# A change to a kernel

A Trainium2 kernel in Tile for eight cores. Each change is traced through the code before it is run; then its result is given, and at the end why.

## The inputs

From the reference program:

~~~python
D_MODEL = 2048
BATCH = 1
SEQ = 256
DEPTH = 1
GRID_W = 64
HEAD_DIM = 128
N_HEADS = D_MODEL // HEAD_DIM
N_HEADS_NA = N_HEADS // 4
N_HEADS_DIL = N_HEADS - N_HEADS_NA
W_NA = N_HEADS_NA * HEAD_DIM
W_DIL = N_HEADS_DIL * HEAD_DIM
NA_ROWS = 8
NA_COLS = 16
NA_QCOLS = 16
NA_KCOLS = NA_QCOLS + NA_COLS
DIL_PAIRS = ((128, 1), (512, 4), (2048, 16))
D_FF = 5632
PLE_DIM = 256
ROPE_THETA = 10000.0
EPS = 1e-6
NEG = -1e30
kernel_name = "hymba_style_na_dilated_macaron_encoder"
_drawn_inputs = setup_float32
def setup_float32(seed: int = 0) -> dict:
    key = jax.random.key(0)
    ks = jax.random.split(key, 24)
    D = D_MODEL
    f32 = jnp.float32
    def nrm(k, shape, scale):
        return jax.random.normal(k, shape, f32) * scale
    def gain(k):
        return 1.0 + 0.05 * jax.random.normal(k, (DEPTH, D), f32)
    return {
        "x": nrm(ks[0], (BATCH, SEQ, D), 1.0),
        "p": nrm(ks[1], (DEPTH, BATCH, SEQ, PLE_DIM), 1.0),
        "ffn1_pre_g": gain(ks[2]),
        "ffn1_w_gate": nrm(ks[3], (DEPTH, D, D_FF), D ** -0.5),
        "ffn1_w_up": nrm(ks[4], (DEPTH, D, D_FF), D ** -0.5),
        "ffn1_w_down": nrm(ks[5], (DEPTH, D_FF, D), D_FF ** -0.5),
        "ffn1_post_g": gain(ks[6]),
        "mix_pre_g": gain(ks[7]),
        "w_qkv": nrm(ks[8], (DEPTH, D, 3 * D), D ** -0.5),
        "na_rpb": nrm(ks[9], (DEPTH, N_HEADS_NA, 2 * NA_ROWS - 1, 2 * NA_COLS - 1), 0.1),
        "out_g": gain(ks[10]),
        "w_o": nrm(ks[11], (DEPTH, D, D), D ** -0.5),
        "mix_post_g": gain(ks[12]),
        "ffn2_pre_g": gain(ks[13]),
        "ffn2_w_gate": nrm(ks[14], (DEPTH, D, D_FF), D ** -0.5),
        "ffn2_w_up": nrm(ks[15], (DEPTH, D, D_FF), D ** -0.5),
        "ffn2_w_down": nrm(ks[16], (DEPTH, D_FF, D), D_FF ** -0.5),
        "ffn2_post_g": gain(ks[17]),
        "ple_pre_g": gain(ks[18]),
        "w_ple_gate": nrm(ks[19], (DEPTH, D, D), D ** -0.5),
        "w_ple_proj": nrm(ks[20], (DEPTH, PLE_DIM, D), PLE_DIM ** -0.5),
        "ple_post_g": gain(ks[21]),
    }
def setup_float32(seed=0):
    import zlib
    import numpy as np
    out = dict(_drawn_inputs(seed))
    spreads = {}
    factors = {'ffn2_pre_g': 2.84, 'ffn2_post_g': 4.12, 'ple_pre_g': 18.896, 'ple_post_g': 3.03}
    for name, (base, spread) in spreads.items():
        noise = np.random.default_rng([zlib.crc32(name.encode()), seed]).standard_normal(out[name].shape)
        drawn = base * np.exp(spread * noise) if base else spread * noise
        out[name] = __import__('jax').numpy.asarray(drawn.astype(out[name].dtype))
    for name, factor in factors.items():
        out[name] = (out[name] * factor).astype(out[name].dtype)
    return out
def setup_inputs():
    return {k: jnp.asarray(v).astype(jnp.bfloat16) for k, v in setup_float32(0).items()}
~~~

## The kernel

This version passes the check below. Parts that the changes do not touch are left out, as marked.

~~~python
import ml_dtypes
import numpy as np
import concourse.bass as bass
from concourse import mybir
BF = mybir.dt.bfloat16
F32 = mybir.dt.float32
U16 = mybir.dt.uint16
ACT = mybir.ActivationFunctionType
ALU = mybir.AluOpType
GR = [list(range(8))]
AX = ("core_a", "core_b", "hbm")
D, FF, SEQ, HD = 2048, 704, 256, 128
EPS = 1e-6
def input_shard_spec():
    col3, row3 = (None, None, AX), (None, AX, None)
    return {
        "ffn1_w_gate": col3,
        "ffn1_w_up": col3,
        "ffn1_w_down": row3,
        "ffn2_w_gate": col3,
        "ffn2_w_up": col3,
        "ffn2_w_down": row3,
# ... lines 23 to 52 left out
def _bf_tables():
    out = np.zeros((128, 272), np.float32)
    out[:, :128] = np.eye(128)
    out[:, 128:256] = 1.0
    out[:, 256:272] = np.tile(np.eye(16), (8, 1))
    j = np.zeros((2, 128, 128))
    for a in range(2):
        for i in range(64):
            j[0, a * 64 + i, a * 64 + 63 - i] = -1.0
    return out.astype(ml_dtypes.bfloat16), j.reshape(256, 128).astype(ml_dtypes.bfloat16)
def kernel(tc, ins, outs):
# ... lines 64 to 71 left out
    E = mybir.EngineType
# ... lines 73 to 77 left out
    ):
        def ps(shape=(128, 512), dt=F32, tag="A"):
            return psum.tile(list(shape), dt, tag=tag, name="ps" + tag, bufs=6 if tag == "A" else 2)
        def sb(shape, dt, name, tag=None):
            return pool.tile(shape, dt, name=name, tag=tag or name)
        def wk(shape, dt, tag, bufs=2):
            return work.tile(list(shape), dt, tag=tag, name=tag, bufs=bufs)
        def load(dst, src, gate=None):
            d = nc.sync.dma_start(out=dst, in_=src)
            if gate is not None:
                tc.add_manual_dep(
                    d.ins,
                    gate.ins.name,
                    mybir.DependencyInfo(mybir.DependencyClass.Sync, mybir.DependencyReason.DATA),
                    reason="keep the DMA queues free for the exchange",
                )
            return d
# ... lines 95 to 107 left out
        def warm(n, p=None):
            p = ps()[:] if p is None else p
            for _ in range(n):
                nc.tensor.matmul(
                    p, lhsT=h1[:, 0, 0:128], rhs=h1[:, 0:2, :].rearrange("p a b -> p (a b)")[:, 0 : p.shape[-1]], start=True, stop=True,
                    skip_group_check=True,
                )
        xs = sb([128, 2, D], BF, "xs", "S1")
        gall = sb([98, 128], BF, "gall")
        def load_x(hf, c0, c1):
            load(xs[:, hf, c0:c1], ins["x"][0][128 * hf : 128 * hf + 128, c0:c1])
# ... lines 119 to 122 left out
        def gu_src(i):
            return (
                ins[f"ffn{i + 1}_w_gate"][0].rearrange("(k p) f -> p k f", p=128),
                ins[f"ffn{i + 1}_w_up"][0].rearrange("(k p) f -> p k f", p=128),
            )
        wg, wu = gu_src(0)
        def load_gu1(k0, k1):
            load(wgu[0][:, k0:k1, 0:704], wg[:, k0:k1, :])
            load(wgu[0][:, k0:k1, 768:1408], wu[:, k0:k1, 0:640])
        def load_mix(k0, k1):
            load(wgu[0][:, k0:k1, 704:768], wu[:, k0:k1, 640:704])
# ... lines 134 to 147 left out
        def load_gain(i):
            load(gall[16 * i : 16 * i + 16, :], ins[gnames[i]][0].rearrange("(a p) -> a p", p=128))
# ... lines 150 to 152 left out
        def load_dn(i, c, gate=None):
            w = ins[f"ffn{i + 1}_w_down"][0]
            cs = slice(512 * c, 512 * c + 512)
            load(wdn[i][:, 0:5, cs], w[0:640, cs].rearrange("(k p) f -> p k f", p=128), gate)
            if c == 0:
                tails = w[640:704, :].rearrange("p (a b f) -> b p a f", a=2, b=2)
                for b in range(2):
                    load(wdt[64 * b : 64 * b + 64], tails[b], gate)
# ... lines 161 to 169 left out
        def load_wq(i, base, gate=None, ks=(0, 8), n=8):
            off = nc.sync.snap(pid * 256 + var * (1024 * (i + 1)) + base, min_val=0, max_val=6144 - 256)
            for a in ks:
                load(
                    wq[i][:, a : a + n],
                    ins["w_qkv"][0].rearrange("(k p) f -> p k f", p=128)[:, a : a + n, bass.ds(off, 256)],
                    gate,
                )
# ... lines 178 to 183 left out
        def load_rp():
            for qr in range(4):
                hf, r = qr // 2, qr % 2
                for e in range(2):
                    src = bass.AP(
                        ins["na_rpb"].tensor if hasattr(ins["na_rpb"], "tensor") else ins["na_rpb"],
                        e * 465 + (7 - qr) * 31 + 15 - 63,
                        [[1, 64], [31, 4], [1, 64]],
                    )
                    load(rp[64 * r : 64 * r + 64, hf, e], src)
# ... lines 194 to 200 left out
        def gain():
            gp = ps((128, 16), BF, "B")
            nc.tensor.transpose(gp[:], g0[:], bt[0:16, 0:16])
            nc.vector.tensor_copy(g0T[:], gp[:])
        def x_sq(hf, c):
            cs = slice(512, 2048) if c else slice(0, 512)
            nc.scalar.activation(jks[:, hf, cs], xs[:, hf, cs], ACT.Square, accum_out=ssx[:, hf, c : c + 1])
        def x_in(hf, d4, step=2, hook=lambda: None):
            tk = slice(128 * hf, 128 * hf + 128)
            tp = ps((128, 4, 128), BF, "B")
            for i in range(4):
                dt = d4 * 4 + i
                nc.tensor.transpose(tp[:, i, :], xs[:, hf, 128 * dt : 128 * dt + 128], ident)
            hook()
            for i in range(0, 4, step):
                dt = d4 * 4 + i
                nc.vector.tensor_tensor(
                    u0[:, dt : dt + step, tk], tp[:, i : i + step], g0T[:, dt : dt + step].unsqueeze(2).to_broadcast([128, step, 128]), ALU.mult
                )
        def x_rstd():
            sx, lnx = wk([128, 2], F32, "ssb"), wk([128, 2], F32, "lnx")
            nc.vector.tensor_tensor(sx[:], ssx[:, :, 0], ssx[:, :, 1], ALU.add)
            nc.scalar.activation(lnx[:], sx[:], ACT.Ln, bias=eps[:], scale=1.0 / D)
            nc.scalar.activation(rx[:], lnx[:], ACT.Exp, scale=-0.5)
        def x_bc():
            hi, lo = wk([128, 2, 128], BF, "sil", 4), wk([128, 2, 128], BF, "sil", 4)
            p = ps((128, 2, 128), F32, "B")
            for hf in range(2):
                nc.vector.tensor_scalar(hi[:, hf, :], ident, rx[:, hf : hf + 1], None, ALU.mult)
                nc.vector.scalar_tensor_tensor(lo[:, hf, :], ident, rx[:, hf : hf + 1], hi[:, hf, :], ALU.mult, ALU.subtract)
            nc.tensor.matmul(p[:], lhsT=ones, rhs=hi[:], start=True, stop=False)
            nc.tensor.matmul(p[:], lhsT=ones, rhs=lo[:], start=False, stop=True)
            nc.vector.tensor_copy(rb[:], p[:])
# ... lines 234 to 242 left out
        with tc.collective(replica_groups=GR, shared_outs=shared, sems=27) as cc:
# ... lines 244 to 259 left out
            def gu_lhs(i, j, m, k):
                c = 640 if j == 5 else 768 * m + 128 * j
                return wgu[i][:, k, c : c + 128]
            def evac(c, dst, src, r=None):
                if c % 2:
                    return nc.scalar.activation(dst, src, ACT.Copy, scale=1.0 if r is None else r)
                if r is not None:
                    return nc.vector.tensor_scalar(dst, src, r, None, ALU.mult)
                return nc.vector.tensor_copy(dst, src)
# ... lines 269 to 304 left out
            def a2a(i, hf, c0, c1, pair=False):
                cs = slice(c0, c1)
                send(rsr[i][hf][:, cs], parts[0][:, hf, cs], pair=("a", i, hf) if pair else None, rearrange="R (S t) d -> S (R t) d")
            def ag(i, hf, n, src):
                send(uag[i][hf][:, n], src.rearrange("p a b -> p (a b)"), pair=(i, hf) if (i, hf) in ((1, 1), (2, 0)) else None, repeat="R p f -> S p R f")
            def bc_tok(g):
                return g.unsqueeze(2).to_broadcast([128, 16, 16])
            def bc_dt(r):
                return r.unsqueeze(1).to_broadcast([128, 16, 16])
            def rstd(p):
                ln, r = wk([128, 16], F32, "ln"), wk([128, 16], F32, "rstd")
                nc.scalar.activation(ln[:], p, ACT.Ln, bias=eps[:], scale=1.0 / D)
                nc.scalar.activation(r[:], ln[:], ACT.Exp, scale=-0.5)
                return r
            def rstd_dve(p, fill=lambda: None, rows=128, cols=16):
                x, t, r = (wk([128, 16], F32, n)[0:rows, 0:cols] for n in ("ln", "nt", "rstd"))
                I32 = mybir.dt.int32
# ... lines 322 to 333 left out
            def bcast_d(r):
                hi, lo = wk([128, 128], BF, "sil", 4), wk([128, 128], BF, "sil", 4)
                nc.vector.tensor_scalar(hi[:], ident, r, None, ALU.mult)
                nc.vector.scalar_tensor_tensor(lo[:], ident, r, hi[:], ALU.mult, ALU.subtract)
                return hi, lo
            def bcast_p(hl_):
                p = ps((128, 128), F32, "B")
                nc.tensor.matmul(p[:], lhsT=ones, rhs=hl_[0][:], start=True, stop=False)
                nc.tensor.matmul(p[:], lhsT=ones, rhs=hl_[1][:], start=False, stop=True)
                return p
            def rope_k(hf, p):
                tk = slice(128 * hf, 128 * hf + 128)
                nc.vector.tensor_tensor(tb[:, :, tk], tb[:, :, tk], p[:].unsqueeze(1).to_broadcast([128, 2, 128]), ALU.mult)
            def rope_q(hf):
                tk = slice(128 * hf, 128 * hf + 128)
                nc.vector.tensor_scalar(tq[:, :, tk], tb[:, :, tk], -(HD**-0.5), None, ALU.mult)
            class Boundary:
                def __init__(s, i, hf):
                    s.i, s.hf = i, hf
                    s.late = (i, hf) in sag
                    s.hidden = (i, hf) in ((1, 1), (2, 0))
                    s.quick = (i, hf) in ((0, 1), (1, 0))
                    s.rd = None
                def red(s, sq):
                    s.rd = wk([128, 16], F32, "red")
                    nc.vector.tensor_reduce(s.rd[:], sq[:].rearrange("p a t -> p t a"), mybir.AxisListType.X, ALU.add)
                def red1(s):
                    s.red(s.sq)
                def red2(s):
                    s.red(s.sq2)
                def ssum(s, dst, sq, column=False):
                    if s.hidden or s.rd is not None:
                        if column:
                            nc.tensor.matmul(dst, lhsT=s.rd[:], rhs=ones32[:, 0:1], start=True, stop=True, skip_group_check=True)
                        else:
                            nc.tensor.matmul(dst, lhsT=ones32[:], rhs=s.rd[:], start=True, stop=True, skip_group_check=True)
                        return
                    for dt in range(16):
                        nc.tensor.matmul(
                            dst, lhsT=sq[:, dt, :] if column else ones, rhs=ones[:, 0:1] if column else sq[:, dt, :],
                            start=dt == 0, stop=dt == 15, skip_group_check=True,
                        )
                def R(s, hook=None):
                    i, hf = s.i, s.hf
                    s.p = ps((128, 256), F32, "B")
                    s.fp = s.p[:].rearrange("p (a t) -> p a t", a=16)
                    for dt in range(16):
                        if dt == 8 and hook is not None:
                            hook()
                        nc.tensor.matmul(s.fp[:, dt, :], lhsT=rsr[i][hf][:, 128 * dt : 128 * dt + 128], rhs=sel, start=True, stop=True)
                    s.sq = wk([128, 16, 16], BF, "sq", 4)
                    nc.scalar.activation(s.sq[:], s.fp, ACT.Square)
                    s.fg = wk([128, 16, 16], F32, "fg", 2)
                    if s.quick:
                        s.fgg, s.hg = wk([128, 16, 16], F32, "fgg", 1), wk([128, 16, 16], F32, "hg", 2)
                        nc.vector.tensor_tensor(s.hg[:], hT[:, hf], bc_tok(gpre[i]), ALU.mult)
                    z = nc.vector.tensor_tensor(s.fg[:], s.fp, bc_tok(gpost[i]), ALU.mult)
                    if s.quick:
                        nc.vector.tensor_tensor(s.fgg[:], s.fg[:], bc_tok(gpre[i]), ALU.mult)
                    return z
                def N1m(s):
                    s.q = ps((128, 32), F32, "B")
                    s.ssum(s.q[:, 0:16], s.sq)
                def N1(s, hook=None, fill=None):
                    s.N1m()
                    return s.N1r(hook, fill)
                def N1r(s, hook=None, fill=None, mid=None):
                    i, hf = s.i, s.hf
                    p1 = s.q[:, 0:16]
                    r = rstd(p1)[:] if fill is None and not s.hidden else rstd_dve(p1, fill or (lambda: None))
                    if hook is not None:
                        hook()
                    def rr(n):
                        return r.unsqueeze(1).to_broadcast([128, n, 16])
# ... lines 408 to 444 left out
                    nc.vector.tensor_tensor(s.hg[:], hT[:, hf], bc_tok(gpre[i]), ALU.mult)
                def N2m(s):
                    if s.late:
                        s.ssum(s.q[0:16, 16:17], s.sq2, True)
                    else:
                        s.ssum(s.q[:, 16:32], s.sq2)
                def N2(s):
                    s.N2m()
                    return s.N2r()
                def N2r(s, fill=lambda: None):
                    i, hf = s.i, s.hf
                    if not s.late:
# ... lines 457 to 476 left out
                def Xp(s, a):
                    i, hf = s.i, s.hf
                    if a == 0:
                        utc[i][hf] = sb([128, 16, 128], BF, f"utc{i}{hf}", f"utc{hf}")
                    n, o = a // 8, a % 8
                    nc.vector.tensor_copy(
                        utc[i][hf][:, a : a + 4, :].rearrange("p a (r t) -> p a r t", r=8),
                        uag[i][hf][:, n].rearrange("p r (a t) -> p a r t", a=8)[:, o : o + 4],
                    )
                def X(s):
                    for a in range(0, 16, 4):
                        s.Xp(a)
            B = [[Boundary(i, hf) for hf in range(2)] for i in range(3)]
            def us_(i, hf, dt):
                return uag[i][hf][:, dt // 8].rearrange("p r (a t) -> p a r t", a=8)[:, dt % 8]
            def ut(i, hf, dt):
                return utc[i][hf][:, dt, :]
            acc = [[ps((128, 2, 2, 128)) for _ in range(3)] for _ in range(2)]
            def ffn1(hf, k0, k1, hook=None, at=(), ms=(0, 1)):
                for j in range(6):
                    for m in ms:
                        if j == 5 and m:
                            continue
                        for k in range(k0, k1):
                            nc.tensor.matmul(
                                acc[hf][j // 2][:, j % 2, m, :], lhsT=gu_lhs(0, j, m, k), rhs=u0[:, k, 128 * hf : 128 * hf + 128],
                                start=k == 0 and m == 0 and j % 2 == 0, stop=k == 15, skip_group_check=True,
                            )
                    if j in at:
                        hook[at.index(j)]()
# ... lines 507 to 522 left out
            def am1_gd(hf, t):
                gr[t] = wk([128, 2, 128], F32, "f1", 5)
                nc.vector.tensor_tensor(gr[t][:], acc[hf][t][:, :, 0, :], rb[:, hf].unsqueeze(1).to_broadcast([128, 2, 128]), ALU.mult)
            def am1_ga(hf, t):
                sl[t] = wk([128, 2, 128], BF, "sil", 4)
                if t < 2:
                    nc.scalar.activation(sl[t][:], gr[t][:], ACT.Silu)
                else:
                    nc.scalar.activation(sl[t][:, 0], gr[t][:, 0], ACT.Silu)
                    nc.scalar.activation(sl[t][64:128, 1], gr[t][0:64, 1], ACT.Silu)
            def am1_g(hf, t):
                am1_gd(hf, t)
                am1_ga(hf, t)
            def am1_h(hf, t):
                tk = slice(128 * hf, 128 * hf + 128)
                if t < 2:
                    nc.vector.tensor_tensor(h1[:, 2 * t : 2 * t + 2, tk], acc[hf][t][:, :, 1, :], sl[t][:], ALU.mult)
                else:
                    nc.vector.tensor_tensor(h1[:, 4, tk], acc[hf][2][:, 0, 1, :], sl[t][:, 0], ALU.mult)
                    for b in range(2):
                        nc.vector.tensor_tensor(h1[64 * b : 64 * b + 64, 5, tk], acc[hf][2][64:128, 1, 0, :], sl[t][64:128, 1], ALU.mult)
# ... lines 544 to 574 left out
            gps = ps((128, 98), BF, "B")
# ... lines 576 to 586 left out
            xop = ps((128, 16, 32), BF, "B")
# ... lines 588 to 599 left out
            def fill():
                if todo:
                    todo.pop(0)()
            def first():
                am1_gd(1, 0)
                am1_ga(1, 0)
            def late():
                am1_gd(1, 1)
                am1_ga(1, 1)
                am1_h(1, 0)
# ... lines 610 to 619 left out
            def n2x():
                B[0][0].N2()
                B[0][0].Xp(0)
                B[0][0].Xp(4)
# ... lines 624 to 633 left out
            def ple_mm(hf, p):
                for c in range(2):
                    nc.tensor.matmul(
                        p, lhsT=pT[:, c, 128 * hf : 128 * hf + 128], rhs=wpp[:, c, :], start=c == 0, stop=c == 1, skip_group_check=True
                    )
# ... lines 639 to 641 left out
            def load_gu2(w, m, c0, c1, ks, n, gate=None):
                for a in ks:
                    load(wgu[1][:, a : a + n, 768 * m + c0 : 768 * m + c1], w[:, a : a + n, c0:c1], gate)
                    gate = None
# ... lines 646 to 648 left out
            vt = sb([128, 2, 256], BF, "vt")
            def qk_mm(m, hf, e, p, hooks={}):
                for k in range(16):
                    if k in hooks:
                        hooks[k]()
                    nc.tensor.matmul(p[:, e, :], lhsT=wq[m][:, k, 128 * e : 128 * e + 128], rhs=ut(0, hf, k), start=k == 0, stop=k == 15)
            def rope(m, hf, p, later=False):
                tk = slice(128 * hf, 128 * hf + 128)
                ct, st = (tb[:, 0, tk], tb[:, 1, tk]) if m else (tq[:, 0, tk], tq[:, 1, tk])
                if m and hf:
                    ra, rb = kab[:, 0], kab[:, 1]
                else:
                    ra, rb = (wk([128, 2, 128], F32, "f1", 5)[:] for _ in range(2))
                def m1(eng=nc.vector):
                    eng.tensor_tensor(ra, p[:], ct.unsqueeze(1).to_broadcast([128, 2, 128]), ALU.mult)
                def m2(a, eng=nc.vector):
                    lo, hi = (0, 64) if a == 0 else (64, 0)
                    eng.tensor_tensor(rb[lo : lo + 64], p[hi : hi + 64], st[hi : hi + 64].unsqueeze(1).to_broadcast([64, 2, 128]), ALU.mult)
                def add(eng=nc.vector):
                    eng.tensor_tensor(qk[m][:, :, tk], ra, rb, ALU.add)
                if later:
                    return m1, m2, add
                m1()
                m2(0)
                m2(1)
                return add
            def v_mm(hf, hooks={}, k0=0, k1=16, p=None):
                p = p or ps((128, 256))
                for k in range(k0, k1):
                    if k in hooks:
                        hooks[k]()
                    nc.tensor.matmul(p[:], lhsT=ut(0, hf, k), rhs=wq[2][:, k, :], start=k == 0, stop=k == 15)
                if k1 == 16:
                    nc.scalar.activation(vt[:, hf, :], p[:], ACT.Copy, scale=sag[0, hf][:].bitcast(F32))
                return p
            def bias_mm(hf, es=(0, 1)):
                t = []
                for e in es:
                    p = ps((128, 256))
                    nc.tensor.matmul(p[:], lhsT=flip[:], rhs=rp[:, hf, e].rearrange("p a b -> p (a b)"), start=True, stop=False, skip_group_check=True)
                    nc.tensor.matmul(p[:], lhsT=ident, rhs=hl[:, hf], start=False, stop=False, skip_group_check=True)
                    t.append(p)
                return t
            ot = []
            class Attention:
                def __init__(s, hf):
                    s.hf, s.tk, s.pe = hf, slice(128 * hf, 128 * hf + 128), {}
                def Sm(s):
                    for e in range(2):
                        for rhs, ks in ((qk[1][:, e, 0:128], slice(0, 128)), (kab[:, 0, e], slice(128, 256)), (kab[:, 1, e], slice(128, 256))):
                            nc.tensor.matmul(s.sc[e][:, ks], lhsT=qk[0][:, e, s.tk], rhs=rhs, start=False, stop=True, skip_group_check=True)
                    s.mx = wk([128, 2], F32, "mx")
                    s.den, s.de = wk([128, 2], F32, "den"), wk([128, 2], F32, "de")
                    s.pr = wk([128, 2, 256], BF, "b1", 4)
                    s.pt = wk([128, 4, 128], BF, "b1", 4)
                def Se(s, e):
                    nc.vector.tensor_reduce(s.mx[:, e : e + 1], s.sc[e][:], mybir.AxisListType.X, ALU.min)
                    nc.scalar.activation(s.pr[:, e, :], s.sc[e][:], ACT.Exp, bias=s.mx[:, e : e + 1], scale=-1.0, **(dict(accum_out=s.den[:, e : e + 1]) if s.hf else {}))
                def S(s):
                    s.Sm()
                    s.Se(0)
                    s.Se(1)
                def T(s, e):
                    tp = ps((128, 2, 128), BF)
                    for kt in range(2):
                        nc.tensor.transpose(tp[:, kt, :], s.pr[:, e, 128 * kt : 128 * kt + 128], ident)
                    nc.vector.tensor_copy(s.pt[:, 2 * e : 2 * e + 2, :], tp[:])
                def AV(s):
                    s.po, dn = ps((128, 256)), ps((128, 256))
                    s.op = s.po[:].rearrange("p (e q) -> p e q", e=2)
                    for e in range(2):
                        for kt in range(2):
                            nc.tensor.matmul(
                                dn[:, 128 * e : 128 * e + 128], lhsT=ones, rhs=s.pt[:, 2 * e + kt, :], start=kt == 0, stop=kt == 1
                            )
                    for e in range(2):
                        for kt in range(2):
                            nc.tensor.matmul(
                                s.op[:, e, :], lhsT=vt[:, kt, 128 * e : 128 * e + 128], rhs=s.pt[:, 2 * e + kt, :], start=kt == 0, stop=kt == 1
                            )
                    s.sq, s.sd = wk([128, 256], BF, "sqo", 1), wk([128, 256], BF, "sqd", 1)
                    nc.scalar.activation(s.sd[:], dn[:], ACT.Square, scale=float(np.sqrt(EPS)))
                    for e in range(2):
                        nc.scalar.activation(s.sq[:, 128 * e : 128 * e + 128], s.op[:, e], ACT.Square)
                def Nm(s):
                    s.sp2 = ps((128, 256))
                    for e in range(2):
                        es = slice(128 * e, 128 * e + 128)
                        nc.tensor.matmul(s.sp2[:, es], lhsT=ones, rhs=s.sd[:, es], start=True, stop=False, skip_group_check=True)
                        nc.tensor.matmul(s.sp2[:, es], lhsT=ones, rhs=s.sq[:, es], start=False, stop=True, skip_group_check=True)
                def Nr(s):
                    ln, s.ro = wk([128, 2, 128], F32, "f1", 5), wk([128, 2, 128], F32, "f1", 5)
                    for e in range(2):
                        nc.scalar.activation(ln[:, e], s.sp2[:, 128 * e : 128 * e + 128], ACT.Ln, scale=1.0 / HD)
                    for e in range(2):
                        nc.scalar.activation(s.ro[:, e], ln[:, e], ACT.Exp, scale=-0.5)
                def No(s):
                    s.on = wk([128, 2, 128], BF, "on")
                    for e in range(2):
                        nc.vector.scalar_tensor_tensor(s.on[:, e, :], s.op[:, e, :], outg[:, e : e + 1], s.ro[:, e, :], ALU.mult, ALU.mult)
                def O(s, c):
                    if s.hf == 0 and c == 0:
                        parts[0] = sb([128, 2, D], BF, "partm", "S3")
                    p = ps()
                    for e in range(2):
                        nc.tensor.matmul(p[:], lhsT=s.on[:, e, :], rhs=wo[:, e, 512 * c : 512 * c + 512], start=e == 0, stop=e == 1)
                    z = evac(1, parts[0][:, s.hf, 512 * c : 512 * c + 512], p[:])
                    if c:
                        a2a(1, 0, 512 * c if c > 1 else 0, 512 * c + 512, c > 1)
                    return z
                def AV1(s):
                    s.po = [ps((128, 128)) for e in range(2)]
                    for e in range(2):
                        for kt in range(2):
                            nc.tensor.matmul(
                                s.po[e][:], lhsT=vt[:, kt, 128 * e : 128 * e + 128], rhs=s.pt[:, 2 * e + kt, :], start=kt == 0, stop=kt == 1
                            )
                    s.on, s.sq = wk([128, 2, 128], BF, "on"), wk([128, 2, 128], BF, "sqo", 1)
                    for e in range(2):
                        nc.scalar.activation(s.on[:, e], s.po[e][:], ACT.Copy, scale=outg[:, e : e + 1])
                def Sq(s):
                    nc.vector.scalar_tensor_tensor(s.de[:], s.den[:], EPS, s.den[:], ALU.mult, ALU.mult)
                    for e in range(2):
                        nc.scalar.activation(s.sq[:, e], s.po[e][:], ACT.Square)
                def Nm1(s):
                    s.sp2 = ps((128, 512), F32, "B")
                    for e in range(2):
                        nc.tensor.matmul(s.sp2[:, e : e + 1], lhsT=s.sq[:, e], rhs=ones[:, 0:1], start=True, stop=True, skip_group_check=True)
                def Nr1(s):
                    ln, s.ro = wk([128, 2], F32, "lno"), wk([128, 2], F32, "ro")
                    for e in range(2):
                        nc.scalar.activation(ln[:, e : e + 1], s.sp2[:, e : e + 1], ACT.Ln, bias=s.de[:, e : e + 1], scale=1.0 / HD)
                    nc.scalar.activation(s.ro[:], ln[:], ACT.Exp, scale=-0.5)
                def Om(s, c):
                    p = [ps(), ps()]
                    for e in range(2):
                        nc.tensor.matmul(p[e][:], lhsT=s.on[:, e, :], rhs=wo[:, e, 512 * c : 512 * c + 512], start=True, stop=True)
                    if not ot:
                        ot.append(sb([128, 4, 512], F32, "ot", "S2"))
                    s.pe[c] = (*p, ot[0][:, c])
                def Oa(s, c):
                    nc.scalar.activation(s.pe[c][2], s.pe[c][0][:], ACT.Copy, scale=s.ro[:, 0:1])
                def Od(s, c):
                    z = nc.vector.scalar_tensor_tensor(
                        parts[0][:, 1, 512 * c : 512 * c + 512], s.pe[c][1][:], s.ro[:, 1:2], s.pe[c][2], ALU.mult, ALU.add
                    )
                    if c % 2:
                        a2a(1, 1, 512 * c - 512, 512 * c + 512, True)
                    return z
            T = [Attention(hf) for hf in range(2)]
            def tables(hf, h):
                rope_k(hf, bcast_p(h))
            B[0][0].Xp(8)
            B[0][0].Xp(12)
            pk = ps((128, 2, 128))
            hl0 = bcast_d(sag[0, 0][:].bitcast(F32))
            qk_mm(1, 0, 0, pk)
            qk_mm(1, 0, 1, pk, {4: lambda: tables(0, hl0), 10: B[0][1].R})
            pq = ps((128, 2, 128))
            pks = wk([128, 2, 128], F32, "f1", 5)
            nc.scalar.activation(pks[:], pk[:], ACT.Copy)
            k1, k2, kadd = rope(1, 0, pks, True)
            k1(nc.gpsimd)
            k2(0, nc.gpsimd)
            def n1():
                z = B[0][1].N1()
                load_gu2(wg, 0, 0, 256, (2,), 4, z)
                load_gu2(wg, 0, 0, 256, (6,), 2)
            qk_mm(0, 0, 0, pq, {4: n1})
            qk_mm(0, 0, 1, pq)
            k2(1, nc.gpsimd)
            kadd(nc.gpsimd)
            rope_q(0)
            m1, m2, add = rope(0, 0, pq, True)
            m1()
            pv = v_mm(0, {}, 0, 10)
            B[0][1].N2m()
            B[0][1].Xp(0)
            B[0][1].Xp(4)
            m2(0)
            B[0][1].Xp(8)
            B[0][1].Xp(12)
            z = B[0][1].N2r()
            m2(1)
            add()
            load(wo[:, 0], wo_src[:, 0], z)
            load(wo[:, 1], wo_src[:, 1])
            load_gu2(wg, 0, 0, 256, (8,), 8)
            load_gu2(wu, 1, 0, 256, (0, 8), 8)
            load(pin[:], ins["p"][0][0].rearrange("(t p) f -> p t f", p=128))
            load(wpp[:], ins["w_ple_proj"][0].rearrange("(k p) f -> p k f", p=128))
            load_gu2(wg, 0, 256, 704, (0,), 4)
            pk = ps((128, 2, 128))
            qk_mm(1, 1, 0, pk)
            qk_mm(1, 1, 1, pk)
            hl1 = bcast_d(sag[0, 1][:].bitcast(F32))
            tables(1, hl1)
            rope(1, 1, pk)
            T[0].sc = bias_mm(0)
            v_mm(0, {}, 10, 16, pv)
            v_mm(1, {2: T[0].S, 10: lambda: T[0].T(0), 13: lambda: T[0].T(1)})
            rope_q(1)
            pq = ps((128, 2, 128))
            qk_mm(0, 1, 0, pq, {6: T[0].AV, 13: T[0].Nm})
            qk_mm(0, 1, 1, pq)
            T[0].Nr()
            T[0].No()
            rope(0, 1, pq)()
            for c in range(4):
                z = T[0].O(c)
            T[1].sc = bias_mm(1)
            load_gu2(wg, 0, 256, 704, (4, 8), 4, z)
            load_gu2(wg, 0, 256, 704, (12, 14), 2)
            T[1].S()
            tp = ps((128, 2, 256), BF)
            for hf in range(2):
                for c in range(2):
                    nc.tensor.transpose(tp[:, c, 128 * hf : 128 * hf + 128], pin[:, hf, 128 * c : 128 * c + 128], ident)
            T[1].T(0)
            T[1].T(1)
            nc.scalar.activation(pT[:], tp[:], ACT.Copy)
            B[1][0].R()
            A1 = T[1]
            A1.AV1()
            B[1][0].N1m()
            def mid():
                A1.Om(0)
                A1.Om(1)
                A1.Nm1()
                A1.Nr1()
                A1.Om(2)
                A1.Oa(0)
                warm(3, A1.sp2[:, 256:512])
                for hf in range(2):
                    ple_mm(hf, A1.sp2[:, 256 * hf : 256 * hf + 256])
            z = B[1][0].N1r(A1.Sq, mid=mid)
            load_gu2(wu, 1, 256, 640, (0,), 4, z)
            load_gu2(wu, 1, 256, 640, (4,), 4)
            B[1][0].red2()
            A1.Od(0)
            A1.Oa(1)
            z = A1.Od(1)
            B[1][0].X()
            gate_ps = {}
            def gu2(hf, j, halves=False, **hooks):
                p, n = ps((128, 2, 128)), 0
                ms = range(2 if j < 5 else 1)
                for k0, k1 in ((0, 8), (8, 16)) if halves else ((0, 16),):
                    for m in ms:
                        for k in range(k0, k1):
                            f = hooks.get(f"at{n}")
                            if f is not None:
                                f()
                            raw = (hf, j) == (0, 0)
                            nc.tensor.matmul(
                                p[:, m, :].rearrange("p (r t) -> p r t", r=8) if raw else p[:, m, :],
                                lhsT=gu_lhs(1, j, m, k), rhs=us_(1, hf, k) if raw else ut(1, hf, k),
                                start=k == 0 and m == 0, stop=k == 15, skip_group_check=True,
                            )
                            n += 1
                gate_ps[hf, j] = p
            am2_sil = {}
            def am2a(hf, j):
                p = gate_ps[hf, j]
                g = p[:, 0, :]
                if not hf:
                    gr = wk([128, 128], F32, "f1", 5)
                    nc.vector.tensor_tensor(gr[:], g, rb[:, 0, :], ALU.mult)
                    g = gr[:]
                sil = am2_sil[hf, j] = wk([128, 128], BF, "sil", 4)
                if j < 5:
                    nc.scalar.activation(sil[:], g, ACT.Silu)
                else:
                    nc.scalar.activation(sil[64:128], g[0:64], ACT.Silu)
            def am2b(hf, j):
                p, sil, tk = gate_ps[hf, j], am2_sil[hf, j], slice(128 * hf, 128 * hf + 128)
                if j < 5:
                    nc.vector.tensor_tensor(h2[:, j, tk], p[:, 1, :], sil[:], ALU.mult)
                else:
                    for b in range(2):
                        nc.vector.tensor_tensor(h2[64 * b : 64 * b + 64, 5, tk], p[64:128, 0, :], sil[64:128], ALU.mult)
            def am2(hf, j):
                am2a(hf, j)
                am2b(hf, j)
            def rb2():
                p = bcast_p(bcast_d(sag[1, 0][:].bitcast(F32)))
                nc.vector.tensor_copy(rb[:, 0, :], p[:])
            def n2():
                B[1][0].N2m()
                B[1][0].N2r()
            load_gu2(wu, 1, 256, 640, (8, 10), 2, z)
            gu2(0, 0, True, at8=n2, at16=lambda: A1.Om(3))
            A1.Oa(2)
            A1.Oa(3)
            nc.scalar.activation(pp[:].rearrange("p a b -> p (a b)"), A1.sp2[:], ACT.Copy)
            A1.Od(2)
            zo = A1.Od(3)
            nc.scalar.preload_act_table_set("silu_and_others")
            load_gu2(wu, 1, 256, 640, (12, 14), 2, zo)
            load(wgu[1][:, :, 704:768], wu[:, :, 640:704])
            load_dn(1, 0)
            load(gpl[:], ins["ple_post_g"][0].unsqueeze(0).to_broadcast([128, 256]))
            load_dn(1, 1)
            load_dn(1, 2)
            load_dn(1, 3)
            gu2(0, 1, at31=rb2)
            am2(0, 0)
            am2(0, 1)
            def r11():
                B[1][1].R()
                B[1][1].red1()
            gu2(0, 2, True, at16=r11)
            gu2(0, 3, at10=B[1][1].N1m)
            todo.extend((lambda: None, lambda: am2a(0, 2), lambda: None, lambda: am2b(0, 2)))
            B[1][1].N1r(hook=lambda: am2a(0, 3), fill=fill)
            am2b(0, 3)
            wpg = sb([128, 16, 256], BF, "wpg", "S2")
            gu2(0, 4)
            am2a(0, 4)
            B[1][1].red2()
            am2b(0, 4)
            gu2(0, 5)
            def n2_11():
                B[1][1].N2m()
                todo.extend((lambda: None, lambda: am2a(0, 5), lambda: None, lambda: am2b(0, 5)))
                z = B[1][1].N2r(fill=fill)
                for a in range(0, 16, 8):
                    load(wpg[:, a : a + 8], ins["w_ple_gate"][0].rearrange("(k p) f -> p k f", p=128)[:, a : a + 8], z)
            down_c(1, 0, h2, 0, n2_11)
            down_c(1, 0, h2, 1)
            B[1][1].X()
            down_c(1, 0, h2, 2)
            wk_ = list(range(16))
            def scale1():
                if wk_:
                    k = wk_.pop(0)
                    nc.vector.tensor_scalar(wpg[:, k, :], wpg[:, k, :], gple[:, k : k + 1], None, ALU.mult)
            down_c(1, 0, h2, 3)
            for hf in range(2):
                nc.vector.tensor_tensor(ppg[:, hf, :], pp[:, hf, :], gpl[:], ALU.mult)
            for _ in range(5):
                scale1()
            gu2(1, 0)
            am2(1, 0)
            gu2(1, 1, at29=B[2][0].R)
            B[2][0].red1()
            am2(1, 1)
            gu2(1, 2, at21=lambda: B[2][0].N1(fill=scale1))
            B[2][0].red2()
            am2(1, 2)
            gu2(1, 3)
            am2(1, 3)
            gu2(1, 4, at26=B[2][0].N2m)
            while wk_:
                scale1()
            am2(1, 4)
            gu2(1, 5)
            am2(1, 5)
            nc.scalar.preload_act_table_set("natural_log_exp_and_others")
            class Ple:
                def __init__(s, hf):
                    s.hf, s.sg, s.yv = hf, {}, {}
                def mm(s, n):
                    p = ps((128, 128))
                    for k in range(16):
                        nc.tensor.matmul(p[:], lhsT=ut(2, s.hf, k), rhs=wpg[:, k, 128 * n : 128 * n + 128], start=k == 0, stop=k == 15)
                    if n == 0:
                        s.ys = wk([128, 2, 130], BF, "ys")
                    s.sg[n] = wk([128, 128], F32, "f1", 5)
                    nc.vector.tensor_scalar(s.sg[n][:], p[:], sag[2, 0][:].bitcast(F32), 44.0, ALU.mult, ALU.min)
                def sig_a(s, n):
                    nc.scalar.activation(s.sg[n][:], s.sg[n][:], ACT.Exp)
                def sig_b(s, n):
                    t = s.sg[n][:]
                    nc.scalar.activation(t, t, ACT.Ln, bias=ones32[:, 0:1])
                    nc.scalar.activation(t, t, ACT.Exp, scale=-1.0)
                def mm2(s):
                    p = [ps((128, 128)) for n in range(2)]
                    for k0 in (0, 8):
                        for n in range(2):
                            for k in range(k0, k0 + 8):
                                nc.tensor.matmul(
                                    p[n][:], lhsT=ut(2, s.hf, k), rhs=wpg[:, k, 128 * n : 128 * n + 128], start=k == 0, stop=k == 15
                                )
                    s.ys = wk([128, 2, 130], BF, "ys")
                    for n in range(2):
                        s.sg[n] = wk([128, 128], BF, "sg")
                        nc.scalar.activation(s.sg[n][:], p[n][:], ACT.Sigmoid, scale=sag[2, 1][:].bitcast(F32))
                def y1(s, n):
                    s.yv_(n)
                    s.ys_(n)
                def yv_(s, n):
                    hf, cs = s.hf, slice(128 * n, 128 * n + 128)
                    s.yv[n] = wk([128, 128], BF, "yv")
                    nc.vector.tensor_tensor(s.yv[n][:], s.sg[n][:], pp[:, hf, cs], ALU.mult)
                def ys_(s, n):
                    hf, cs = s.hf, slice(128 * n, 128 * n + 128)
                    nc.vector.tensor_tensor(s.ys[:, n, 0:128], s.sg[n][:], ppg[:, hf, cs], ALU.mult)
                def y2(s, n, dve=True):
                    junk, acc = wk([128, 128], BF, "junk"), s.ys[:, n, 128:130].bitcast(F32)
                    if dve:
                        z = nc.vector.tensor_tensor_reduce(
                            out=junk[:], in0=s.yv[n][:], in1=s.yv[n][:], scale=1.0, scalar=0.0, op0=ALU.mult, op1=ALU.add, accum_out=acc
                        )
                    else:
                        z = nc.scalar.activation(junk[:], s.yv[n][:], ACT.Square, accum_out=acc)
                    send(yag[s.hf][:, :, n], s.ys[:, n], raw=True, pair=("y", s.hf), repeat="R p f -> S p R f")
                    return z
                o = ()
                def H(s, c0=0, c1=4):
                    s.o = list(s.o)
                    for c in range(c0, c1):
                        p = ps()
                        s.o.append(p)
                        for i in range(4):
                            nc.tensor.matmul(
                                p[:, 128 * i : 128 * i + 128], lhsT=ut(2, s.hf, 4 * c + i), rhs=ident, start=i == 0, stop=False,
                                skip_group_check=True,
                            )
                def F(s, hook=None):
                    hf = s.hf
                    ssy = wk([128, 1], F32, "ssy")
                    nc.vector.tensor_reduce(ssy[:], yag[hf][:, :, :, 128:130].bitcast(F32), mybir.AxisListType.XYZ, ALU.add)
                    if hook is not None:
                        hook()
                    if hf:
                        lny, ry = wk([128, 1], F32, "lny"), wk([128, 1], F32, "ry")
                        nc.scalar.activation(lny[:], ssy[:], ACT.Ln, bias=eps[:], scale=1.0 / D)
                        nc.scalar.activation(ry[:], lny[:], ACT.Exp, scale=-0.5)
                        ry = ry[:]
                    else:
                        ry = rstd_dve(ssy[:], fill, cols=1)
                    s.ry = ry
                def D(s):
                    s.dg = wk([128, 128], BF, "dg")
                    nc.vector.tensor_scalar(s.dg[:], ident, s.ry, None, ALU.mult)
                def ob(s):
                    if parts[1] is None:
                        parts[1] = sb([128, 2, D], BF, "ob", "wq0")
                    return parts[1][:, s.hf]
                def yb(s, b, n):
                    return yag[s.hf][:].rearrange("p r n f -> p (r n) f")[:, b : b + n, 0:128]
                def actm(s, c):
                    nc.tensor.matmul(
                        s.o[c][:].rearrange("p (b f) -> p b f", b=4), lhsT=s.dg[:], rhs=s.yb(4 * c, 4), start=False, stop=True,
                        skip_group_check=True,
                    )
                def acte(s, c):
                    nc.scalar.activation(s.ob()[:, 512 * c : 512 * c + 512], s.o[c][:], ACT.Copy)
                def act(s, c):
                    s.actm(c)
                    s.acte(c)
                def dve(s, c, b0=0, n=4):
                    k = slice(128 * b0, 128 * (b0 + n))
                    nc.vector.scalar_tensor_tensor(
                        s.ob()[:, 512 * c : 512 * c + 512][:, k].rearrange("p (b f) -> p b f", b=n), s.yb(4 * c + b0, n), s.ry,
                        s.o[c][:, k].rearrange("p (b f) -> p b f", b=n), ALU.mult, ALU.add,
                    )
                def store(s, c0, c1, gate=None, eng=None):
                    if eng is not None:
                        eng.dma_start(out=out[128 * s.hf : 128 * s.hf + 128, c0:c1], in_=s.ob()[:, c0:c1])
                        return
                    load(out[128 * s.hf : 128 * s.hf + 128, c0:c1], s.ob()[:, c0:c1], gate)
            L = [Ple(hf) for hf in range(2)]
            down_c(1, 1, h2, 0)
            B[2][0].X()
            B[2][0].N2r()
            for c in range(1, 4):
                down_c(1, 1, h2, c)
            L[0].mm(0)
            L[0].sig_a(0)
            L[0].sig_b(0)
            L[0].mm(1)
            L[0].y1(0)
            L[0].y2(0)
            B[2][1].R()
            L[0].sig_a(1)
            L[0].H(0, 2)
            B[2][1].N1(lambda: L[0].sig_b(1))
            L[0].y1(1)
            L[0].y2(1)
            L[0].H(2, 4)
            warm(6)
            B[2][1].N2m()
            Xp = B[2][1].Xp
            Xp(0)
            Xp(4)
            Xp(8)
            B[2][1].N2r()
            nc.scalar.preload_act_table_set("sigmoid_and_others")
            Xp(12)
            L[1].mm2()
            def y0():
                L[1].y1(0)
                L[1].y2(0)
            def y1():
                L[1].y1(1)
                return L[1].y2(1)
            todo.extend([lambda: None, lambda: None, lambda: None, y0, lambda: None, y1])
            L[0].F()
            assert not todo
            L[0].D()
            nc.scalar.preload_act_table_set("natural_log_exp_and_others")
            L[0].dve(0)
            L[0].act(3)
            L[0].actm(2)
            L[0].store(0, 512)
            L[0].store(1536, 2048)
            L[0].dve(1, 0, 2)
            L[1].H()
            L[1].F(lambda: L[0].dve(1, 2, 2))
            L[0].acte(2)
            L[0].store(512, 1024)
            L[0].store(1024, 1536)
            L[1].D()
            L[1].dve(0)
            L[1].store(0, 512)
            L[1].act(2)
            L[1].dve(1)
            L[1].act(3)
            L[1].store(1024, 1536)
            L[1].store(512, 1024, eng=nc.gpsimd)
            L[1].store(1536, 2048, eng=nc.scalar)
~~~

## The check

Each version is built for the chip and then run in the instruction-level simulator with its race detector on. The run must end, and the outputs must be finite and agree with the reference within bounds. A version can fail by a data race, a semaphore race, a deadlock, NaN or inf, wrong values, a read of memory that it has not written, or a refusal by the build. The simulator fills memory that was never written with NaN and refuses most reads of bytes that still belong to an earlier tile. Tile gives a tile its slot at its first write; tiles of one tag take their slots in the order in which the code first writes them, while other ready work may be reordered; a deadlock over slots is found when the kernel is built.

## Change 1, to the kernel above

~~~diff
--- before.py
+++ after.py
@@ -846,11 +846,11 @@
             rope(1, 1, pk)
             T[0].sc = bias_mm(0)
             v_mm(0, {}, 10, 16, pv)
-            v_mm(1, {2: T[0].S, 10: lambda: T[0].T(0), 13: lambda: T[0].T(1)})
+            pv = v_mm(1, {2: T[0].S, 10: lambda: T[0].T(0)}, 0, 12, ps((128, 256), F32, "B"))
             rope_q(1)
             pq = ps((128, 2, 128))
-            qk_mm(0, 1, 0, pq, {6: T[0].AV, 13: T[0].Nm})
-            qk_mm(0, 1, 1, pq)
+            qk_mm(0, 1, 0, pq, {0: lambda: T[0].T(1), 8: T[0].AV})
+            qk_mm(0, 1, 1, pq, {1: T[0].Nm})
             T[0].Nr()
             T[0].No()
             rope(0, 1, pq)()
@@ -860,12 +860,14 @@
             load_gu2(wg, 0, 256, 704, (4, 8), 4, z)
             load_gu2(wg, 0, 256, 704, (12, 14), 2)
             T[1].S()
+            v_mm(1, {}, 12, 14, pv)
             tp = ps((128, 2, 256), BF)
             for hf in range(2):
                 for c in range(2):
                     nc.tensor.transpose(tp[:, c, 128 * hf : 128 * hf + 128], pin[:, hf, 128 * c : 128 * c + 128], ident)
             T[1].T(0)
             T[1].T(1)
+            v_mm(1, {}, 14, 16, pv)
             nc.scalar.activation(pT[:], tp[:], ACT.Copy)
             B[1][0].R()
             A1 = T[1]
~~~

### Trace

1. The hunks, in order.
 - Hunk 1, `v_mm(1, ...)`: now runs k = 0 to 11 into `ps((128, 256), F32, "B")`, returned as `pv`. It carries `T[0].S` and `T[0].T(0)`, but no longer `T[0].T(1)`.
 - Hunk 1, `qk_mm(0, 1, 0, pq, ...)`: `T[0].T(1)` at k = 0 and `T[0].AV` at k = 8. `Nm` moves to k = 1 of the e = 1 call.
 - Hunk 2: `v_mm(1, {}, 12, 14, pv)` after `T[1].S()`, and `v_mm(1, {}, 14, 16, pv)` after `T[1].T(1)`. Both touch `pv`, `wq[2]`, `utc[0][1]`; the last also touches `vt[:, 1, :]`.

2. Operands of the split product. `v_mm` is called as `(hf, hooks, k0, k1, p)`, which matches all three calls. The tile is 128 x 256 fp32, 1 KiB per partition, inside one 2 KiB bank. `start=k == 0` holds at k = 0 only and `stop=k == 15` at k = 15 only. Trips are k = 0..11, 12..13, 14..15: sixteen terms, each once. The Trainium skill's PSUM page says a matmul without first_mm adds where the written bit is set, and that first_mm clears its whole bank and quadrants. Is another group opened in this bank meanwhile? A live tile keeps its own slot padded to a bank, so none is. The sum itself is sound.

3. Does the long-lived "B" tile starve its tag? The tag has 2 slots. The earlier user nearby is `bcast_p(hl1)`, read by `rope_k`. After `pv`, the printed calls up to the last piece use tag A: `tp`, `po`, `dn`, `sp2`, `O`, `bias_mm`. `B[1][0].R` takes "B" only after the k = 14..15 piece in the code, and one slot remains for it anyway. On these lines no cycle appears.

4. Tag A, 6 slots, around `AV` of half 0: `pq` is one, the `T(1)` transpose tile one, `po` and `dn` two, later `sp2` one. The two `sc` tiles end with the `Exp` reads in `S`, before `T`. The earlier `T(0)` tile ends with its copy into `pt`. Dropping the default tag A tile for V frees one slot. At `T[1].S`, two score tiles are live, and `tp` and the transpose tiles follow; `po` and `sp2` of half 0 have had their last reads in `No` and `Nr`. No excess is found.

5. Softmax inputs of `AV`. `T(1)` at k = 0 writes `s.pt[:, 2:4, :]`; `T(0)` wrote `s.pt[:, 0:2, :]`. `AV` at k = 8 reads all four after those writes. `Nm` reads `s.sd` and `s.sq`, which `AV` writes before it. That ordering closes.

6. Who writes `vt` before `AV` reads it? The reading line is `nc.tensor.matmul(s.op[:, e, :], lhsT=vt[:, kt, 128 * e : 128 * e + 128], ...)` with `for kt in range(2)`. Trips:
 - e = 0, kt = 0: reads `vt[:, 0, 0:128]`.
 - e = 0, kt = 1: reads `vt[:, 1, 0:128]`.
 - e = 1, kt = 1: reads `vt[:, 1, 128:256]`.

 The only printed writer is `if k1 == 16: nc.scalar.activation(vt[:, hf, :], p[:], ACT.Copy, ...)`. For hf = 0 it ran at `v_mm(0, {}, 10, 16, pv)`. For hf = 1 the first call has k1 = 12: 12 is not 16, so nothing is written.

7. When does the hf = 1 write come? The call with k1 = 14 also skips it; only `v_mm(1, {}, 14, 16, pv)` writes it. That stands after `T[1].T(1)`, after `T[0].AV`, `Nm`, `No` and all four `T[0].O(c)`. Could Tile move the write ahead of the read? Dependencies come from accesses in code order, so the later write becomes a write after read and waits for `AV`. The kernel has one layer and `vt = sb([128, 2, 256], BF, "vt")` is created once, under its own tag, so no previous trip left values under that name.

8. What the read meets: bytes of half the `vt` tile with no earlier write. They are NaN-filled if never used, or belong to an earlier occupant of those bytes. Either way they feed `s.op`, then `Square` into `s.sq`, `on`, `partm` and the exchange. `T[1].AV1` is not affected, since it comes after the last piece.

9. Weighing: the PSUM split, slots and ordering of `pt` hold. The certain fault, on every schedule, is `T[0].AV` reading `vt[:, 1, :]` before its first write. The unwritten read comes before any NaN in an output, so the forecast is a failure by reading unwritten memory; NaN is the consequence that could be named instead.

Verdict before the run: it reads memory that it has not written, or goes out of bounds (chance of passing: 2 in 100).

### Result

The version read memory that it had not written, or went out of bounds.

~~~text
concourse.bass_interp.WorkerFailure: Worker process crashed during simulation: 1 (exit code 1), 2 (exit code 1), 3 (exit code 1), 4 (exit code 1), 5 (exit code 1), 6 (exit code 1), 8 (exit code 1)
Worker 1 raised RuntimeError: Attempt to read data for sbuf tensor vt_895 (id: 86) accessed memory that's uninitialized
(The other workers' errors are in this exception's `raised`, and on stderr.)
~~~

## Trying a fix

Steps 6 and 7 found this fault. `vt_895` (id 86) in Worker 1's error is their `vt`, whose half `vt[:, 1, :]` `T[0].AV` reads too early. The repair must complete k = 12 to 15 and the copy into `vt` between `T[0].T(1)` and that read.

~~~diff
--- before.py
+++ after.py
@@ -850,5 +850,5 @@
             rope_q(1)
             pq = ps((128, 2, 128))
-            qk_mm(0, 1, 0, pq, {0: lambda: T[0].T(1), 8: T[0].AV})
+            qk_mm(0, 1, 0, pq, {0: lambda: T[0].T(1), 2: lambda: v_mm(1, {}, 12, 14, pv), 4: lambda: v_mm(1, {}, 14, 16, pv), 8: T[0].AV})
             qk_mm(0, 1, 1, pq, {1: T[0].Nm})
             T[0].Nr()
@@ -861,5 +861,4 @@
             load_gu2(wg, 0, 256, 704, (12, 14), 2)
             T[1].S()
-            v_mm(1, {}, 12, 14, pv)
             tp = ps((128, 2, 256), BF)
             for hf in range(2):
@@ -868,5 +867,4 @@
             T[1].T(0)
             T[1].T(1)
-            v_mm(1, {}, 14, 16, pv)
             nc.scalar.activation(pT[:], tp[:], ACT.Copy)
             B[1][0].R()
~~~

The call with k1 = 16 now stands at k = 4, so its copy fills `vt[:, 1, :]` before `AV` at k = 8. The sixteen terms still come once each. The open `pq` group lies in another bank than `pv`. Tag B holds `pv` for a shorter time, and tag A has `pq`, `po` and `dn` at `AV`, within 6 slots. Left-out users of the tags or changed scheduling remain a small risk. Chance of passing: 93 in 100.

The patched version passed the check.

The patched version passed, though not run on a chip. It cures the fault: the k1 = 16 call at hook 4 fills `vt[:, 1, :]` before `AV` at hook 8. The cause's "must complete ... between `T[0].T(1)` and that read" is too narrow: only the read bounds the copy. The tag "B" tile, the three calls and the later `T(1)`, `AV` and `Nm` stay; the late V pieces around `T[1].T(0)` and `T[1].T(1)` are given up.

## Why change 1 failed

The deciding rule is that Tile takes dependencies from accesses in code order, so a writer placed after a reader waits for it instead of feeding it. Here the code gives that order, and the run confirms it. Before the change, the full `v_mm(1, ...)` with its default k1 = 16 filled the second half of `vt` ahead of `AV`.

The fault would be met on a chip too (not run): by the code, `AV` would use whatever those SBUF bytes held as the values for keys 128 to 255.

The trace in hindsight. The forecast was right. Steps 6 and 7 decided it, and they hold. Step 2's recount holds as well: 12 + 2 + 2 = 16 products, one start at k = 0 and one stop at k = 15, and 256 fp32 make 1 KiB.

Step 8 left open whether the bytes would be unwritten or an earlier tile's; the message settles it as uninitialized. The slot doubts of steps 3 and 4 are settled for the build, since the simulation began. Step 3 covered the printed calls only; `send` is left out, but the finding does not rest on it. The patched version keeps the three-call split with the tag "B" tile and passes, which bears out that the split itself was sound.

To carry over. When a product is split or moved later, look for a guarded copy-out such as `if k1 == 16:` and check that the piece which triggers it still precedes the first reader of every half of the destination.
